# Feed-forward input projection: one seven-product block group per column chunk, with the weight-slot pool sized to match

A Trainium2 kernel in raw Bass, reviewed for correctness before it was run.

## The reference

~~~python
import math
import jax, jax.numpy as jnp
from jax import lax
import numpy as np
D_MODEL = 2048
BATCH = 1
SEQ = 256
DEPTH = 1
SB_HEADS = 4
SB_HEAD_DIM = 256
SB_WIDTH = SB_HEADS * SB_HEAD_DIM
Q_BLOCK = 128
K_BLOCK = 128
GM_GROUPS = 4
GM_CHUNK = 128
GM_WIDTH = 512
GM_GROUP_DIM = GM_WIDTH // GM_GROUPS
S5_WIDTH = 512
S5_GROUP_DIM = 16
S5_GROUPS = S5_WIDTH // S5_GROUP_DIM
S5_STATE = 64
S5_DT_MIN = 1e-3
S5_DT_MAX = 1e-1
N_BRANCH = 3
MEM_LEN = 256
X_HEADS = 4
X_HEAD_DIM = 128
X_WIDTH = X_HEADS * X_HEAD_DIM
FFN_HIDDEN = ((8 * D_MODEL + 3 * 256 - 1) // (3 * 256)) * 256
RMS_EPS = 1e-6
OFF_Q = SB_WIDTH
OFF_K = OFF_Q + SB_WIDTH
OFF_V = OFF_K + SB_WIDTH
OFF_GM = OFF_V + 2 * GM_WIDTH
OFF_S5 = OFF_GM + S5_WIDTH
N_IN = OFF_S5 + N_BRANCH * D_MODEL
kernel_name = "hybrid_sb_gmlp_s5_gated_block"
def rms_norm(x, gain):
    xf = x.astype(jnp.float32)
    y = xf * lax.rsqrt(jnp.mean(xf * xf, axis=-1, keepdims=True) + RMS_EPS)
    return (y * gain.astype(jnp.float32)).astype(x.dtype)
def stick_breaking_attention(q, k, v):
    b, h, s, dh = q.shape
    nb = s // Q_BLOCK
    scale = dh ** -0.5
    kb_idx = jnp.arange(K_BLOCK)
    u_strict = (kb_idx[:, None] > kb_idx[None, :]).astype(jnp.float32)
    outs = []
    for i in range(nb):
        klen = (i + 1) * Q_BLOCK
        nkb = klen // K_BLOCK
        qi = q[:, :, i * Q_BLOCK:(i + 1) * Q_BLOCK]
        ki = k[:, :, :klen]
        vi = v[:, :, :klen]
        z = jnp.einsum('bhqd,bhkd->bhqk', qi, ki, preferred_element_type=jnp.float32) * scale
        qpos = i * Q_BLOCK + jnp.arange(Q_BLOCK)
        mask = jnp.arange(klen)[None, :] < qpos[:, None]
        ls_neg = jax.nn.log_sigmoid(-z)
        log_1m = jnp.where(mask, ls_neg, 0.0).reshape(b, h, Q_BLOCK, nkb, K_BLOCK)
        local = jnp.einsum('bhqcj,js->bhqcs', log_1m, u_strict)
        blk = jnp.sum(log_1m, axis=-1)
        c_idx = jnp.arange(nkb)
        m_strict = (c_idx[:, None] > c_idx[None, :]).astype(jnp.float32)
        carry = jnp.einsum('bhqc,cd->bhqd', blk, m_strict)
        log_w = (z + ls_neg).reshape(b, h, Q_BLOCK, nkb, K_BLOCK) + local + carry[..., None]
        w = jnp.where(mask, jnp.exp(log_w.reshape(b, h, Q_BLOCK, klen)), 0.0)
        o = jnp.einsum('bhqk,bhkd->bhqd', w.astype(v.dtype), vi, preferred_element_type=jnp.float32)
        outs.append(o.astype(v.dtype))
    return jnp.concatenate(outs, axis=2)
def spatial_gating(uv, v_gain, w_s, b_s):
    u, v = jnp.split(uv, 2, axis=-1)
    v = rms_norm(v, v_gain)
    b, s, _ = v.shape
    vc = v.reshape(b, s // GM_CHUNK, GM_CHUNK, GM_GROUPS, GM_GROUP_DIM)
    causal = jnp.tril(jnp.ones((GM_CHUNK, GM_CHUNK), dtype=bool))
    w = jnp.where(causal[None], w_s, 0.0).astype(v.dtype)
    mixed = jnp.einsum('gts,bcsgd->bctgd', w, vc) + b_s.T.astype(v.dtype)[None, None, :, :, None]
    return u * mixed.reshape(b, s, GM_WIDTH)
def _ssm_combine(left, right):
    a1r, a1i, b1r, b1i = left
    a2r, a2i, b2r, b2i = right
    return (a2r * a1r - a2i * a1i,
            a2r * a1i + a2i * a1r,
            a2r * b1r - a2i * b1i + b2r,
            a2r * b1i + a2i * b1r + b2i)
def s5_layer(u, lam_re, lam_im, log_dt, b_re, b_im, c_re, c_im, d_skip, w_glu):
    bsz, s, _ = u.shape
    f32 = jnp.float32
    ug = u.reshape(bsz, s, S5_GROUPS, S5_GROUP_DIM).astype(f32)
    lr, li = lam_re.astype(f32), lam_im.astype(f32)
    dt = jnp.exp(log_dt.astype(f32))[:, None]
    mag = jnp.exp(lr * dt)
    a_re, a_im = mag * jnp.cos(li * dt), mag * jnp.sin(li * dt)
    den = lr * lr + li * li
    x_ = a_re - 1.0
    f_re = (x_ * lr + a_im * li) / den
    f_im = (a_im * lr - x_ * li) / den
    br, bi = b_re.astype(f32), b_im.astype(f32)
    bb_re = f_re[..., None] * br - f_im[..., None] * bi
    bb_im = f_re[..., None] * bi + f_im[..., None] * br
    bu_re = jnp.einsum('bsgc,gnc->bsgn', ug, bb_re)
    bu_im = jnp.einsum('bsgc,gnc->bsgn', ug, bb_im)
    shp = (1, s, S5_GROUPS, S5_STATE)
    ar = jnp.broadcast_to(a_re[None, None], shp)
    ai = jnp.broadcast_to(a_im[None, None], shp)
    _, _, x_re, x_im = lax.associative_scan(_ssm_combine, (ar, ai, bu_re, bu_im), axis=1)
    y = (jnp.einsum('bsgn,gcn->bsgc', x_re, c_re.astype(f32))
         - jnp.einsum('bsgn,gcn->bsgc', x_im, c_im.astype(f32))
         + d_skip.astype(f32).reshape(S5_GROUPS, S5_GROUP_DIM) * ug)
    y = jax.nn.gelu(y.reshape(bsz, s, S5_WIDTH)).astype(u.dtype)
    a, g = jnp.split(y @ w_glu, 2, axis=-1)
    return a * jax.nn.sigmoid(g)
def memory_cross_attention(h, mem_n, w_q, w_kv, w_o):
    b, s, _ = h.shape
    q = (h @ w_q).reshape(b, s, X_HEADS, X_HEAD_DIM)
    k, v = jnp.split(mem_n @ w_kv, 2, axis=-1)
    k = k.reshape(b, MEM_LEN, X_HEADS, X_HEAD_DIM)
    v = v.reshape(b, MEM_LEN, X_HEADS, X_HEAD_DIM)
    z = jnp.einsum('bshd,bmhd->bhsm', q, k, preferred_element_type=jnp.float32) * (X_HEAD_DIM ** -0.5)
    p = jax.nn.softmax(z, axis=-1).astype(v.dtype)
    o = jnp.einsum('bhsm,bmhd->bshd', p, v)
    return o.reshape(b, s, X_WIDTH) @ w_o
def setup_inputs(seed: int = 0) -> dict:
    key = jax.random.key(seed)
    ks = jax.random.split(key, 32)
    L, D = DEPTH, D_MODEL
    def nrm(k, shape, fan_in):
        return jax.random.normal(k, shape, jnp.float32) * (fan_in ** -0.5)
    def gain(k, shape):
        return 1.0 + 0.02 * jax.random.normal(k, shape, jnp.float32)
    n_idx = jnp.arange(S5_STATE, dtype=jnp.float32)
    return {
        "x": jax.random.normal(ks[0], (BATCH, SEQ, D), jnp.float32),
        "mem": jax.random.normal(ks[1], (BATCH, MEM_LEN, D), jnp.float32),
        "mix_pre_gain": gain(ks[2], (L, D)),
        "mix_post_gain": gain(ks[3], (L, D)),
        "w_in": nrm(ks[4], (L, D, N_IN), D),
        "gm_v_gain": gain(ks[5], (L, GM_WIDTH)),
        "gm_w_s": nrm(ks[6], (L, GM_GROUPS, GM_CHUNK, GM_CHUNK), GM_CHUNK),
        "gm_b_s": gain(ks[7], (L, GM_GROUPS, GM_CHUNK)),
        "s5_lam_re": -0.5 + 0.01 * jax.random.normal(ks[8], (L, S5_GROUPS, S5_STATE), jnp.float32),
        "s5_lam_im": jnp.pi * n_idx + 0.01 * jax.random.normal(ks[9], (L, S5_GROUPS, S5_STATE), jnp.float32),
        "s5_log_dt": jax.random.uniform(ks[10], (L, S5_GROUPS), jnp.float32,
                                        minval=math.log(S5_DT_MIN), maxval=math.log(S5_DT_MAX)),
        "s5_b_re": nrm(ks[11], (L, S5_GROUPS, S5_STATE, S5_GROUP_DIM), 2 * S5_GROUP_DIM),
        "s5_b_im": nrm(ks[12], (L, S5_GROUPS, S5_STATE, S5_GROUP_DIM), 2 * S5_GROUP_DIM),
        "s5_c_re": nrm(ks[13], (L, S5_GROUPS, S5_GROUP_DIM, S5_STATE), 2 * S5_STATE),
        "s5_c_im": nrm(ks[14], (L, S5_GROUPS, S5_GROUP_DIM, S5_STATE), 2 * S5_STATE),
        "s5_d": jax.random.normal(ks[15], (L, S5_WIDTH), jnp.float32),
        "s5_w_glu": nrm(ks[16], (L, S5_WIDTH, 2 * S5_WIDTH), S5_WIDTH),
        "w_br_a": nrm(ks[17], (L, SB_WIDTH, D), SB_WIDTH),
        "w_br_b": nrm(ks[18], (L, GM_WIDTH, D), GM_WIDTH),
        "w_br_c": nrm(ks[19], (L, S5_WIDTH, D), S5_WIDTH),
        "w_out": nrm(ks[20], (L, D, D), D),
        "xattn_pre_gain": gain(ks[21], (L, D)),
        "xattn_post_gain": gain(ks[22], (L, D)),
        "mem_gain": gain(ks[23], (L, D)),
        "w_xq": nrm(ks[24], (L, D, X_WIDTH), D),
        "w_xkv": nrm(ks[25], (L, D, 2 * X_WIDTH), D),
        "w_xo": nrm(ks[26], (L, X_WIDTH, D), X_WIDTH),
        "ffn_pre_gain": gain(ks[27], (L, D)),
        "ffn_post_gain": gain(ks[28], (L, D)),
        "w_ffn_in": nrm(ks[29], (L, D, 2 * FFN_HIDDEN), D),
        "w_ffn_out": nrm(ks[30], (L, FFN_HIDDEN, D), FFN_HIDDEN),
    }
def reference(x, mem, mix_pre_gain, mix_post_gain, w_in, gm_v_gain, gm_w_s, gm_b_s,
              s5_lam_re, s5_lam_im, s5_log_dt, s5_b_re, s5_b_im, s5_c_re, s5_c_im, s5_d,
              s5_w_glu, w_br_a, w_br_b, w_br_c, w_out, xattn_pre_gain, xattn_post_gain,
              mem_gain, w_xq, w_xkv, w_xo, ffn_pre_gain, ffn_post_gain, w_ffn_in, w_ffn_out):
    b, s, d = x.shape
    for l in range(DEPTH):
        h = rms_norm(x, mix_pre_gain[l])
        proj = h @ w_in[l]
        q, k, v, gm_uv, s5_u, gates = jnp.split(proj, [OFF_Q, OFF_K, OFF_V, OFF_GM, OFF_S5], axis=-1)
        to_heads = lambda t: t.reshape(b, s, SB_HEADS, SB_HEAD_DIM).transpose(0, 2, 1, 3)
        y_a = stick_breaking_attention(to_heads(q), to_heads(k), to_heads(v))
        y_a = y_a.transpose(0, 2, 1, 3).reshape(b, s, SB_WIDTH) @ w_br_a[l]
        y_b = spatial_gating(jax.nn.gelu(gm_uv), gm_v_gain[l], gm_w_s[l], gm_b_s[l]) @ w_br_b[l]
        y_c = s5_layer(s5_u, s5_lam_re[l], s5_lam_im[l], s5_log_dt[l], s5_b_re[l], s5_b_im[l],
                       s5_c_re[l], s5_c_im[l], s5_d[l], s5_w_glu[l]) @ w_br_c[l]
        g = jax.nn.sigmoid(gates).reshape(b, s, N_BRANCH, d)
        merged = g[:, :, 0] * y_a + g[:, :, 1] * y_b + g[:, :, 2] * y_c
        x = x + rms_norm(merged @ w_out[l], mix_post_gain[l])
        h = rms_norm(x, xattn_pre_gain[l])
        m = rms_norm(mem, mem_gain[l])
        x = x + rms_norm(memory_cross_attention(h, m, w_xq[l], w_xkv[l], w_xo[l]), xattn_post_gain[l])
        h = rms_norm(x, ffn_pre_gain[l])
        gt, up = jnp.split(h @ w_ffn_in[l], 2, axis=-1)
        x = x + rms_norm((jax.nn.silu(gt) * up) @ w_ffn_out[l], ffn_post_gain[l])
    return x
_drawn_inputs = setup_inputs
def setup_inputs(seed=0):
    import zlib
    import numpy as np
    out = dict(_drawn_inputs(seed))
    spreads = {}
    factors = {'mix_pre_gain': 2.837,
     'mix_post_gain': 3.756,
     'gm_v_gain': 8.0,
     'gm_b_s': 6.261,
     's5_lam_re': 64.0,
     's5_lam_im': 33.648,
     's5_log_dt': 34.648,
     's5_b_re': 46.504,
     's5_b_im': 46.784,
     's5_c_re': 46.2,
     's5_c_im': 47.792,
     'xattn_pre_gain': 4.467,
     'xattn_post_gain': 13.451,
     'mem_gain': 3.202,
     'ffn_pre_gain': 11.316,
     'ffn_post_gain': 21.761}
    for name, (base, spread) in spreads.items():
        noise = np.random.default_rng([zlib.crc32(name.encode()), seed]).standard_normal(out[name].shape)
        drawn = base * np.exp(spread * noise) if base else spread * noise
        out[name] = __import__('jax').numpy.asarray(drawn.astype(out[name].dtype))
    for name, factor in factors.items():
        out[name] = (out[name] * factor).astype(out[name].dtype)
    return out
~~~

## The kernel before

This version passed the check below.

Parts that the change does not touch are left out, as marked.

~~~python
from contextlib import ExitStack
import math
import concourse.bass as bass
from concourse import mybir
F32 = mybir.dt.float32
F32R = mybir.dt.float32r
BF16 = mybir.dt.bfloat16
ACT = mybir.ActivationFunctionType
ALU = mybir.AluOpType
AX = mybir.AxisListType
P = 128
HALVES = 2
SEQ = P * HALVES
D = 2048
NC = 512
KT = D // P
UK = 2
RING = 4
CU = KT // UK
HEADS, HDIM = 4, 256
GROUPS, GCHUNK = 4, 128
S5_PAIRS, S5_TILES = 16, 4
STATE, GCH = 64, 16
XHEADS, XDIM = 4, 128
FFN = 5632
OFF_GATES = 3072 + 1024 + 512
OFF_S5 = 3072 + 1024
EPS = 1e-6
U_S5, U_PRE, U_PROJ, U_MID, U_GLU, U_GATE = 0, 8, 32, 96, 104, 108
U_BR, U_OUT, U_MK, U_XQ, U_MV = 172, 204, 236, 244, 252
U_XO, U_FI, U_FO, U_END = 260, 268, 444, 532
G_S5, G_PRE, G_PROJ, G_MID, G_GLU, G_GATE, G_BR, G_OUT, G_MK, G_XQ, G_MV, G_XO, G_FI, G_FO = (
    0, 1, 4, 12, 13, 15, 23, 35, 39, 40, 41, 42, 46, 47)
T_GLU, T_BR, T_X1 = 0, 2, 10
FO_SPLITS, FO_LAST = 53, 56
S_FI = U_FI + 12
B11, B12, B22, B21 = range(4)
PAIRS = (0, 1, 2, 1, 2, 1, 2, 1, 2, 1, 1)
EARLY_SLOTS, GROUP_SLOTS = 4, 2
SLOTS = RING + EARLY_SLOTS + GROUP_SLOTS
class Body:
    def __init__(self, i, v):
        self.i, self.p, self.first = i, PAIRS[i], v
def late_units():
    steps, bodies = [], []
    def now():
        return S_FI + len(steps)
    def step(key, made=0, sums=()):
        steps.append((key, made, sums))
    made = 0
    def total(dst, minuend, subtrahend, splits):
        nonlocal made
        made += 1
        return (dst, minuend, subtrahend, splits, made)
    rest = [("up", 0, j) for j in range(4, CU)]
    for i in range(1, 11):
        b = Body(i, now())
        bodies.append(b)
        k = [[("block", i, g, n) for n in range(4)] for g in range(b.p)]
        for g in range(b.p):
            step(k[g][B11])
        b.p1 = now()
        t1 = [total(k[g][B11], k[g][B12], k[g][B11], now()) for g in range(b.p)]
        step(rest[0], 0, t1)
        for g in range(b.p):
            step(k[g][B11], t1[g][4])
        b.p5 = now()
        t2 = [total(k[g][B11], k[g][B22], k[g][B11], now()) for g in range(b.p)]
        for g in range(b.p):
            step(k[g][B21], 0, t2 if g == 0 else ())
        for g in range(b.p):
            step(k[g][B11], t2[g][4])
        b.p6 = now()
        t3 = [total(k[g][B12], k[g][B22], k[g][B12], 0) for g in range(b.p)]
        step(rest[1], 0, t3)
        t4 = [total(k[g][B11], k[g][B21], k[g][B11], b.p6) for g in range(b.p)]
        for g in range(b.p):
            step(k[g][B12], t3[g][4], t4 if g == 0 else ())
        b.p7 = now()
        for g in range(b.p):
            step(k[g][B22])
        step(rest[2])
        for g in range(b.p):
            step(k[g][B11], t4[g][4])
        b.up = tuple(rest)
        for key in rest[3:]:
            step(key)
        b.blocks = now()
        for j in range(2 * b.p, CU):
            step(("gate", i, j))
        rest = [("up", i, j) for j in range(2 * b.p, CU)]
        b.end = now()
    for key in rest:
        step(key)
    s_fo, n_out = now(), 0
    def out_plain(count):
        nonlocal n_out
        for _ in range(count):
            step(("out", n_out))
            n_out += 1
    def out_pair():
        nonlocal n_out
        b11, b12, b22, b21 = k = [("out", n_out + n) for n in range(4)]
        n_out += 4
        step(b11)
        t1 = total(b11, b12, b11, now())
        t3 = total(b12, b22, b12, 0)
        step(b11, t1[4], (t1, t3))
        t2 = total(b11, b22, b11, now())
        step(b12, t3[4], (t2,))
        step(b11, t2[4])
        step(b22)
        t4 = total(b11, b21, b11, now() - 1)
        step(b21, 0, (t4,))
        step(b11, t4[4])
    for count in (12, 8, 4):
        out_plain(count)
        out_pair()
    out_plain(8)
    for count in (4, 8, 4, 4):
        out_plain(count)
        out_pair()
    out_plain(8)
    first, last = {}, {}
    for n, (key, _, sums) in enumerate(steps):
        for k in [key] + [k for t in sums for k in t[:3]]:
            first.setdefault(k, S_FI + n)
            last[k] = S_FI + n
    free = [S_FI - RING + 1 + k for k in range(RING)] + [0] * (SLOTS - RING)
    rounds = [S_FI // RING] * RING + [0] * (SLOTS - RING)
    loads, place = [], {}
    for key in sorted(first, key=lambda k: first[k]):
        slots = list(range(RING))
        if last[key] < bodies[9].blocks:
            slots += range(RING, RING + EARLY_SLOTS)
        if bodies[1].first <= first[key] and last[key] < bodies[7].blocks:
            slots += range(RING + EARLY_SLOTS, SLOTS)
        slot = min(slots, key=lambda k: free[k])
        assert free[slot] <= first[key]
        rounds[slot] += 1
        place[key] = slot, rounds[slot] * 16
        loads.append((key, slot, free[slot]))
        free[slot] = last[key] + 1
    plan = {}
    for n, (key, t, sums) in enumerate(steps):
        plan[S_FI + n] = place[key] + (t, [tuple(place[k] for k in a[:3]) + a[3:] for a in sums])
    return loads, plan, bodies, s_fo, now()
LATE_LOADS, LATE_STEPS, BODIES, S_FO, S_END = late_units()
N_X, N_GM, N_Y1, N_MEM, N_X1, N_Y2, N_X2, N_Y3 = range(8)
C_MIX, C_XAT, C_MEM, C_FFN, C_LRE, C_LIM, C_LDT, C_D, C_BS, C_END = 0, 16, 32, 48, 64, 80, 96, 112, 116, 120
OUT_PARTS = ((0, 0, 1024), (0, 1024, 2048), (1, 0, 512), (1, 512, 1024), (1, 1024, 1536), (1, 1536, 2048))
TWO_PI = 2 * math.pi
PI_A = 6.28125
PI_B = 0.0019350051879882812
PI_C = TWO_PI - PI_A - PI_B
ROUND = 1.5 * 2 ** 23
PI_MAX = 3.1415925
class Chain:
    def __init__(self, engine, sem):
        self.engine, self.sem, self.count, self.offset = engine, sem, 0, 0
    def enter(self, reg, first, per):
        self.entered, self.per = self.count, per
        self.offset = (reg - first) * per if first else reg * per
    def leave(self, n):
        assert self.count - self.entered == self.per, (self.count - self.entered, self.per)
        self.count, self.offset = self.entered + n * self.per, 0
    def link(self, instruction):
        instruction.then_inc(self.sem, 1)
        self.count += 1
        self.engine.wait_ge(self.sem, self.offset + self.count)
def trunk(nc, units, x, x_t, mem, mem_t, columns, gm_ws_t, s5_b_t, s5_c_t, gm_v_gain,
          mix_post_gain, xattn_post_gain, ffn_post_gain, out):
    with ExitStack() as ctx:
        base = (nc.sbuf_base + 31) // 32 * 32
        KB = 1024
        def at(name, kb, shape, dt=F32):
            return nc.alloc_sbuf_tensor_at(name, [P] + shape, dt, offset=base + int(kb * KB))
        def ps(name, shape):
            return ctx.enter_context(nc.psum_tensor(name, shape, F32))
        def sem(name):
            return ctx.enter_context(nc.semaphore(name))
        raw = at("raw", 0, [RING, UK, NC])
        late_raw = [raw[:, k] for k in range(RING)] + [at(f"raw{kb}", kb, [UK, NC])[:] for kb in (112, 116, 156, 160, 104, 148)]
        w_hi = at("w_hi", 16, [RING, UK, NC], F32R)
        w_lo = at("w_lo", 32, [RING, UK, NC], F32R)
        xT_hi = at("xT_hi", 48, [KT, SEQ], F32R)
        xT_lo = at("xT_lo", 64, [KT, SEQ], F32R)
        x_raw = at("x_raw", 80, [KT, SEQ])
        x_tok = at("x_tok", 96, [HALVES, D])
        proj = at("proj", 80, [32, HALVES, P])
        yaT_hi = at("yaT_hi", 80, [8, SEQ], F32R)
        yaT_lo = at("yaT_lo", 88, [8, SEQ], F32R)
        ycT_hi = at("ycT_hi", 96, [4, SEQ], F32R)
        ycT_lo = at("ycT_lo", 100, [4, SEQ], F32R)
        gT_hi = at("gT_hi", 112, [4, SEQ], F32R)
        gT_lo = at("gT_lo", 116, [4, SEQ], F32R)
        ybT_hi = at("ybT_hi", 120, [4, SEQ], F32R)
        ybT_lo = at("ybT_lo", 124, [4, SEQ], F32R)
        vgain = at("vgain", 120, [NC])
        yc = at("yc", 128, [HALVES, NC])
        gates = at("gates", 132, [12, HALVES, NC])
        cosT = at("cosT", 132, [S5_PAIRS, P])
        sinT = at("sinT", 140, [S5_PAIRS, P])
        tabA = at("tabA", 148, [S5_PAIRS, P // 2])
        tabB = at("tabB", 152, [S5_PAIRS, P // 2])
        tabC = at("tabC", 156, [S5_PAIRS, P // 2])
        tabD = at("tabD", 160, [S5_PAIRS, P // 2])
        m1 = at("m1", 148, [4, SEQ])
        m2 = at("m2", 152, [4, SEQ])
        v_re = at("v_re", 156, [4, SEQ])
        v_im = at("v_im", 160, [4, SEQ])
        s5u = at("s5u", 180, [S5_TILES, HALVES, P])
        B_all = at("B_all", 184, [S5_TILES, 2, P])
        C_all = at("C_all", 188, [S5_TILES, 2, P])
        u_st = at("u_st", 192, [HALVES, P])
        B_st = at("B_st", 193, [2, P])
        uT = at("uT", 195, [SEQ])
        Cp = at("Cp", 197, [2, P])
        y_sb = at("y_sb", 198, [SEQ])
        g_sb = at("g_sb", 199, [SEQ])
        ang = at("ang", 200, [8, S5_PAIRS])
        sinA = at("sinA", 200.5, [8, S5_PAIRS])
        cosA = at("cosA", 201, [8, S5_PAIRS])
        prm = at("prm", 201.5, [16, S5_PAIRS])
        carry = at("carry", 202.5 - 4 * 4 * 4 / 1024, [4, 4])
        sig_g = at("sig_g", 132, [HALVES, NC])
        q_st = at("q_st", 180, [2, HALVES, P])
        k_st = at("k_st", 182, [2, HALVES, P])
        v_st = at("v_st", 184, [2, HALVES, P])
        qkT = at("qkT", 186, [4, 2, 2, HALVES, 32])
        kT = at("kT", 116, [2, SEQ])
        qk_blk0 = at("qk_blk0", 124, [4, 2, 2, HALVES, 32])
        qk_blk = at("qk_blk", 112, [4, 2, 2, HALVES, 32])
        z_sb = at("z_sb", 190, [384])
        ez = at("ez", 191.5, [384])
        lz = at("lz", 193, [384])
        sp = at("sp", 194.5, [384])
        zm = at("zm", 196, [384])
        wz = at("wz", 197.5, [384])
# ... lines 240 to 360 left out
        def _(sp_):
# ... lines 362 to 389 left out
            for n, (key, slot, splits) in enumerate(LATE_LOADS):
                if splits:
                    sp_.wait_ge(lo_ready, splits)
                elif slot < RING + EARLY_SLOTS:
                    sp_.wait_ge(x2_ready, 8)
                else:
# ... lines 396 to 488 left out
        def _(act):
# ... lines 490 to 843 left out
            for b in BODIES:
                i = b.i
                for v in range(b.first, b.end):
# ... lines 847 to 862 left out
                    if v == b.blocks - 1 and i > 1:
                        act.wait_ge(lo_ready, b.blocks)
                        hidden_hi(i - 1)
                    if v == b.blocks and i == 1 and max(PAIRS) > 1:
                        s_hi_part(1)
                    split_late(v + RING)
# ... lines 869 to 910 left out
        def _(dve):
# ... lines 912 to 1027 left out
            def s5_angles(step):
# ... lines 1029 to 1036 left out
                else:
                    reduce_angle(ang[:], sinA[:])
                    own.link(v_.tensor_scalar(ang[:], ang[:], PI_MAX, -PI_MAX, ALU.min, ALU.max))
                    v_.scalar_tensor_tensor(cosA[:], ang[:], -1.0, ang[:], ALU.mult, ALU.max).then_inc(prm_ang, 1)
            def s5_magnitude(step):
                if step == 0:
                    dve.wait_ge(prm_sin, 2)
                    own.link(v_.tensor_scalar(p_(XC), p_(XR), 0.5, -0.5, ALU.min, ALU.max))
                    own.link(v_.tensor_scalar(p_(PO), p_(XC), 1.0 / math.factorial(10), None, ALU.mult))
                    for k in range(9, 5, -1):
# ... lines 1047 to 1056 left out
            def table_level(k, parts):
                L = 1 << k
# ... lines 1059 to 1216 left out
            def head(i, more):
                ub = i * 16 + U_GATE
                for j in range(16):
# ... lines 1220 to 1225 left out
                    if j == 5:
                        dve.wait_ge(l_ready, i + 1)
                        own.link(v_.scalar_tensor_tensor(sp[:], z_sb[:], 0.0, lz[:], ALU.max, ALU.add))
                        own.link(v_.tensor_tensor(zm[:], z_sb[:], sp[:], ALU.subtract))
                        v_.tensor_tensor(sp[:, 0:P], sp[:, 0:P], lt[:], ALU.mult)
# ... lines 1231 to 1324 left out
            MX, NB, SUM, INV = range(4)
            for j in range(CU):
# ... lines 1327 to 1329 left out
                if j == 2:
                    dve.wait_ge(xz_done, 1)
                    own.link(v_.tensor_reduce(xsm[:, MX], side[:].rearrange("p a (h m) -> p (a h) m", h=2), AX.X, ALU.max))
                    v_.tensor_scalar(xsm[:, NB], xsm[:, MX], -(XDIM ** -0.5), None, ALU.mult).then_inc(xmax_ready, 1)
                if j in (4, 5):
# ... lines 1335 to 1460 left out
            for b in BODIES:
                i = b.i
                for v in range(b.first, b.end):
# ... lines 1464 to 1470 left out
                    if v == b.blocks:
                        if i > 1:
                            hidden_lo(i - 1)
                        hidden_product(i - 1)
                        if i == 1 and max(PAIRS) > 1:
                            x_sums(1)
                    if v == b.blocks + 2:
                        if i == 1 and max(PAIRS) > 1:
                            x_sums_lo(1)
                        hidden_turn(i)
# ... lines 1481 to 1971 left out
def kernel(**inputs):
# ... lines 1973 to 1997 left out
    for i in range(11):
        left, right = [column_chunk(x["w_ffn_in"], c + i * NC) for c in (0, FFN)]
        for j in range(CU):
            late["gate", i, j], late["up", i, j] = left[j:j + 1], right[j:j + 1]
        for g in range(PAIRS[i]):
            for n, block in enumerate(blocks_of(left, right, g)):
                late["block", i, g, n] = block
# ... lines 2005 to 2041 left out
    for name, a in laid.items():
        a = _np.ascontiguousarray(a)
        arrays[f"in_{name}"] = a
        args.append(nc.dram_tensor(f"in_{name}", a.shape, _mybir.dt.from_np(a.dtype), kind="ExternalInput").ap())
    args.append(nc.dram_tensor("out_0", (1, SEQ, D), F32, kind="ExternalOutput").ap())
# ... lines 2047 to 2050 left out
~~~

## The change

The late feed-forward schedule multiplies part of each gate/up chunk by a seven-product 2x2 block scheme. This version uses one such group in every chunk from 1 to 10, instead of alternating one and two. With no second group, the second set of activation sums is not built. The two extra raw weight slots that helped hold two groups are also dropped, leaving four ring slots and four early slots. Loads, steps, sums and waits are regenerated from `PAIRS` by `late_units()`.

~~~diff
--- before.py
+++ after.py
@@ -34,10 +34,10 @@
 T_GLU, T_BR, T_X1 = 0, 2, 10
 FO_SPLITS, FO_LAST = 53, 56
 S_FI = U_FI + 12
 B11, B12, B22, B21 = range(4)
-PAIRS = (0, 1, 2, 1, 2, 1, 2, 1, 2, 1, 1)
-EARLY_SLOTS, GROUP_SLOTS = 4, 2
+PAIRS = (0, 1, 1, 1, 1, 1, 1, 1, 1, 1, 1)
+EARLY_SLOTS, GROUP_SLOTS = 4, 2 if max(PAIRS) > 1 else 0
 SLOTS = RING + EARLY_SLOTS + GROUP_SLOTS
 class Body:
     def __init__(self, i, v):
         self.i, self.p, self.first = i, PAIRS[i], v
~~~

## The check

The check is the build for the chip, then a run in the instruction-level simulator with its race detector on. The run must end, and the outputs must be finite and agree with the reference within bounds. The ways it can end:

A. it passes
B. a data race: two accesses to the same memory (SBUF, PSUM or DRAM) that nothing orders, a PSUM bank conflict among them
C. a semaphore race: a wait that different increments can meet, or an increment or clear that is not ordered with a wait and can change what the wait sees
D. deadlock or hang: instructions wait on each other for ever, whether the build finds the cycle, the simulator stops, or the run times out
E. NaN or inf turns up in an output or on the way
F. wrong values: finite, but they differ from the reference by more than the check allows
G. a read of memory that was never written or still holds another tile's data, or an access out of bounds
H. the build refuses the kernel: no space, an operand or instruction that the hardware rules do not allow, or a check of the builder such as low-precision accumulation
I. the chip stops the program with an error

## The review, before the run

**What is regenerated.** `2 if max(PAIRS) > 1 else 0` binds only to the second tuple member, so `EARLY_SLOTS=4`, `GROUP_SLOTS=0`, `SLOTS=8`. `late_raw` still lists ten buffers. Entries 8 and 9 (at 104 and 148 KB) are never placed, because `range(RING + EARLY_SLOTS, SLOTS)` is empty. The last branch of the SP wait is then never taken, so whatever it waits for cannot hang SP.

**Step counts.**
- Body 1 is unchanged at 17 steps: seven products, four leftover `up` units and six gates (280 to 296).
- Bodies 2 to 10 take 7 + 6 + 6 = 19 steps each.
- With the six final `up` units, `S_FO` is 280 + 17 + 171 + 6 = 474. It was 486.
- The difference is 12, a multiple of `RING`, so the output phase keeps its ring phase. `S_END` moves from 595 to 583.
- One group with six leftover units was already exercised by body 10, and one group in odd bodies by 1, 3, 5, 7 and 9. Only the combination of an odd body with six leftover units is new.

**Raw slots, worked for body 2.** After body 1 the slot release values are 290 (slot 4), 291 (3), 292 (5), 293 (1), 294 (6), 295 (7), 296 (0) and 297 (2).
- B11 (first use 297) takes slot 4, and `up 1,2` (298) takes 3.
- B12 (298) takes 5, B21 (300) takes 1 and B22 (300) takes 6.
- The other `up` units take 7, 0, 2, 3 and 7.
- Every release value is at or below the first use, so `assert free[slot] <= first[key]` holds. At most four blocks plus one plain unit are live, against eight slots.
- Keys living to `bodies[9].blocks` or later use only the four ring slots. An output pair never needs more than four.

**Load against reader.** SP waits `lo_ready` at the slot's last use plus one, and later steps cannot be needed to reach that value. A load first needed at step f waits only for splits below f, so there is no cycle. Per-slot counts come from `rounds[slot] * 16`, and each reload follows the previous use.

**In-place sums.** This is a doubtful place, because the engine making them is in omitted code. The t1, t2 and t4 sums overwrite B11 with split waits of `now()`, `now()` and `b.p6`, each just past the last B11 split. The t3 sum overwrites B12 before B12's only product. B21's last access is the t4 sum, attached to the B12 step. Its slot is reloaded after that step's low split. In body 1 that is `lo_ready >= 287`, with an identical placement in the passing version, so the sum-before-split order was already tested.

**Early slots against hidden activations.** Early slots accept only keys with `last[key] < bodies[9].blocks`. `act.wait_ge(lo_ready, b.blocks)` precedes `hidden_hi(i - 1)`, and `b.blocks` is recomputed. The low part on DVE follows at `v == b.blocks`. Removing the group slots only removes writers from 104 and 148 KB.

**Second-group sums.** All three visible producers (`s_hi_part(1)`, `x_sums(1)`, `x_sums_lo(1)`) are guarded by `max(PAIRS) > 1`, so they vanish together on ACT and DVE. `Chain.link` counts at build time, so skipped links leave no gap. The least trusted place is the omitted TensorE code. An unconditional wait for the second sums, or a shared semaphore threshold that counted them, would hang. No block with g = 1 remains to need them, and the matching guards suggest this configuration was provided for.

**PSUM.** Body shape, not group count, sets which gate and up accumulations are open. One group opens no extra accumulator compared with two. The bank code itself is not shown.

**Inputs and numerics.** `late["block", i, g, n]` is filled for `range(PAIRS[i])`, and every gate and up unit is present. A group replaces units j < 2 of both gate and up. The gate loop and the next `rest` both start at `2 * b.p`, so each k unit is counted once. Fewer block products mean less cancellation, so accuracy should not get worse.

Chances: A 0.86, B 0.03, C 0.02, D 0.04, E 0.005, F 0.02, G 0.01, H 0.01, I 0.005.

Forecast: A

## The result

The version passed the check. It also gave the right result on a Trainium2 chip.

## An earlier try

An earlier version of this change deadlocked:

~~~text
DeadlockException: Deadlock detected!
simulate(): machine quiescent with 18 timeline(s) still parked — deadlock:
  core 0 I-2350: parked on SemWait { wait: SyncWait { sync_type: semaphore, id: 108, ant_name: Some("w_landed8"), wait_mode: sem_ge_imm, wait_value: Some(16), wait_reg: None }, receive_overhead_ns: 4 }
  core 0 I-286: parked on SemWait { wait: SyncWait { sync_type: semaphore, id: 204, ant_name: Some("s_lo"), wait_mode: sem_ge_imm, wait_value: Some(2), wait_reg: None }, receive_overhead_ns: 0 }
  core 0 I-4787: parked on SemWait { wait: SyncWait { sync_type: semaphore, id: 110, ant_name: Some("hi_ready"), wait_mode: sem_ge_imm, wait_value: Some(298), wait_reg: None }, receive_overhead_ns: 7 }
  core 0 I-4790: parked on DeviceAcquire { device: Engine { engine: DVE, component: WAIT_STAGE }, role: OTHER, parts: DeviceParts { mask: 65535, mode: 0 } }
  core 0 I-8774: parked on DeviceAcquire { device: Engine { engine: PE, component: WAIT_STAGE }, role: OTHER, parts: DeviceParts { mask: 65535, mode: 0 } }
[cut]
~~~

From that version to this one:

~~~diff
--- before.py
+++ after.py
@@ -30,19 +30,19 @@
 U_BR, U_OUT, U_MK, U_XQ, U_MV = 172, 204, 236, 244, 252
 U_XO, U_FI, U_FO, U_END = 260, 268, 444, 532
 G_S5, G_PRE, G_PROJ, G_MID, G_GLU, G_GATE, G_BR, G_OUT, G_MK, G_XQ, G_MV, G_XO, G_FI, G_FO = (
     0, 1, 4, 12, 13, 15, 23, 35, 39, 40, 41, 42, 46, 47)
 T_GLU, T_BR, T_X1 = 0, 2, 10
 FO_SPLITS, FO_LAST = 53, 56
 S_FI = U_FI + 12
 B11, B12, B22, B21 = range(4)
 PAIRS = (0, 1, 1, 1, 1, 1, 1, 1, 1, 1, 1)
-EARLY_SLOTS, GROUP_SLOTS = 4, 2
+EARLY_SLOTS, GROUP_SLOTS = 4, 2 if max(PAIRS) > 1 else 0
 SLOTS = RING + EARLY_SLOTS + GROUP_SLOTS
 class Body:
     def __init__(self, i, v):
         self.i, self.p, self.first = i, PAIRS[i], v
 def late_units():
     steps, bodies = [], []
     def now():
         return S_FI + len(steps)
     def step(key, made=0, sums=()):
~~~

## Why

**The earlier try decides the main point.** It had the same `PAIRS`, with one group per body, but kept `GROUP_SLOTS` at 2. It deadlocked. The only difference to the passing version is `2 if max(PAIRS) > 1 else 0`.

**How that deadlock came about.** Body 1 takes 17 steps, 280 to 296, so body 2 starts at 297. With two group slots, slots 8 and 9 open to keys with `bodies[1].first <= first[key]` and start at `free` 0. Body 2's B11 is first used at 297, and `min(slots, key=lambda k: free[k])` gives it slot 8. Its round is 1, so its reader waits for 1 * 16. The report shows that wait: `w_landed8`, `wait_value: Some(16)`.

That load has `splits` equal to 0, so `if splits:` fails. Slot 8 also fails `elif slot < RING + EARLY_SLOTS`, which is 8 < 8, so SP takes the `else`. The body of that `else` is left out. The parked `s_lo` wait for 2 fits it, but the report does not name its engine.

**Order in the code.** In the version before, the sums of the second group are made in body 1. `s_hi_part(1)` and `x_sums(1)` come at `b.blocks`, step 291, and `x_sums_lo(1)` at step 293. Each call comes ahead of the split of step 297, which needs slot 8, on its engine (pass 293 ends with `split_late(297)`), so SP's wait could be met.

With `max(PAIRS)` at 1, all three calls disappear. By its name, `s_lo` is raised by these sums; if so, the second group's increment disappears with them. SP then stays at its wait, the load behind it is never issued, and the reader of `w_landed8` stays parked. `hi_ready` never reaches 298, which fits one count per finished step up to 297, and its waiter parks too. This is a wait whose producer was removed; no cycle of waits is needed to explain it.

**Why this version is free of it.** With `GROUP_SLOTS` at 0, `SLOTS` is 8 and `range(RING + EARLY_SLOTS, SLOTS)` is empty. No key gets slot 8 or 9, so the `else` is never reached. The three calls that make the second sums and the slots behind the `else` now depend on the same `max(PAIRS) > 1`.

**Eight slots are enough.** `assert free[slot] <= first[key]` checks each placement while the module builds, and the version passed. In body 2, B11 takes slot 4 (free at 290), B12 slot 5 (292), B21 slot 1 (293) and B22 slot 6 (294). All are at or below the first uses 297, 298 and 300. The earlier try was built with the same assert and reached the simulator. The assert therefore checks space over time, and says nothing about semaphores.

**Reloads of a slot.** SP waits `sp_.wait_ge(lo_ready, splits)`, where `splits` is the slot's last use plus one. The reader waits `rounds[slot] * 16`. The Trainium skill's page "DMA: Bandwidth & Descriptors" warns against two loads in flight on one semaphore. Here the name `w_landed8` in the earlier try's report points to one semaphore per slot, and by the plan a slot is loaded again only after its previous use.

**First loads of slots 4 to 7.** These have `splits` 0 and wait `x2_ready`. Body 1 is unchanged, and its B11, `up 0,4`, B12 and B21 still take these slots.

**Not settled.** The TensorE and PSUM code is left out, as is the body of the `else`. That `s_lo` belongs to the second sums rests on names. Two groups without the extra slots, or the guards removed with one group, were not run.

## On a chip

This version also gave the right result on a Trainium2 chip, so for it the simulator's pass was borne out; how many runs or which timings that covers is not shown. The earlier try was not run on a chip; the Trainium skill's page "Debugging Trainium Hangs" lists an unsatisfiable set of semaphore waits as a cause of kernel hangs, so a hang there is to be expected, not shown.

## The review in hindsight

The forecast was right. The deciding step is in the first paragraph: entries 8 and 9 "are never placed", and "The last branch of the SP wait is then never taken, so whatever it waits for cannot hang SP." The earlier try parked at a wait that fits this branch. The second half of the argument, that the three producers "vanish together", is the other side of the same pairing. The review kept the two facts apart and did not say that keeping the slots while losing the producers would hang.

The slot numbers hold when recomputed: the release values after body 1, body 2's placements, and 474 for `S_FO` all come out as stated.

One real gap is small. "A load first needed at step f waits only for splits below f, so there is no cycle" covers only loads with nonzero `splits`. First loads of slots 4 to 7 take the printed `x2_ready` branch, which the review passes over. Body 1's unchanged placements would have closed it.

## What to carry to other kernels

When a setting turns a feature off, list every semaphore that the feature's code raised and look for waits that are still issued. Here removing the producers while slots guarded, as far as the names show, by their semaphore stayed in the pool deadlocked, and tying the slot count to the same condition cured it. A build-time assert on slot lifetimes does not cover this: the deadlocked version got past it. Follow the first load into each kind of slot through its own wait branch.
